# A change to a kernel

A Trainium2 kernel in Tile. Each change is traced through the code before it is run; then its result is given, and at the end why.

## The inputs

From the reference program:

~~~python
D_MODEL = 1024
BATCH = 1
SEQ = 256
DEPTH = 2
CTX_LEN = 256
GRID_W = 64
HEAD_DIM = 64
ROPE_BASE = 10000.0
EPS = 1e-6
BLOCK = 128
DIFF_HEADS = D_MODEL // (2 * HEAD_DIM)
DIFF_V_DIM = 2 * HEAD_DIM
HY_WIDTH = D_MODEL
HY_BANDS = 16
HY_EMB_DIM = 1 + 2 * HY_BANDS
HY_FF = 64
HY_FAST_DECAY = 0.3
HY_SLOW_DECAY = 1.5
HY_TARGET = 1e-2
SHORT_CONV = 3
SWA_Q_HEADS = D_MODEL // HEAD_DIM
SWA_KV_HEADS = 4
SWA_GROUP = SWA_Q_HEADS // SWA_KV_HEADS
WINDOW = 128
N_BRANCH = 3
N_EXPERTS = 16
D_EXPERT = 1024
CAPACITY_FACTOR = 2
IN_WIDTHS = (DIFF_HEADS * 2 * HEAD_DIM, DIFF_HEADS * 2 * HEAD_DIM, DIFF_HEADS * DIFF_V_DIM,
             3 * HY_WIDTH, SWA_Q_HEADS * HEAD_DIM, SWA_KV_HEADS * HEAD_DIM, SWA_KV_HEADS * HEAD_DIM,
             N_BRANCH * D_MODEL)
D_IN = sum(IN_WIDTHS)
kernel_name = "hybrid_diffattn_hyena_swa_ecmoe_dit"
_drawn_inputs = setup_inputs
def setup_inputs(seed: int = 0) -> dict:
    key = jax.random.key(seed)
    ks = jax.random.split(key, 28)
    D, L = D_MODEL, DEPTH
    def nrm(k, shape, s):
        return jax.random.normal(k, shape, jnp.float32) * s
    return {
        'x': nrm(ks[0], (BATCH, SEQ, D), 1.0),
        'c': nrm(ks[1], (BATCH, D), 1.0),
        'ctx': nrm(ks[2], (BATCH, CTX_LEN, D), 1.0),
        'c_ctx': nrm(ks[3], (D,), 1.0),
        'w_mod': nrm(ks[4], (L, D, 6 * D), 0.5 * D ** -0.5),
        'b_mod': nrm(ks[5], (L, 6 * D), 0.02),
        'norm1_g': 1.0 + nrm(ks[6], (L, D), 0.02),
        'norm2_g': 1.0 + nrm(ks[7], (L, D), 0.02),
        'w_in': nrm(ks[8], (L, D, D_IN), D ** -0.5),
        'diff_lambda': nrm(ks[9], (L, 4, HEAD_DIM), 0.1),
        'diff_subln_g': 1.0 + nrm(ks[10], (L, DIFF_V_DIM), 0.02),
        'hy_conv_w': nrm(ks[11], (L, SHORT_CONV, 3 * HY_WIDTH), SHORT_CONV ** -0.5),
        'hy_conv_b': nrm(ks[12], (L, 3 * HY_WIDTH), 0.02),
        'hy_ff_w1': nrm(ks[13], (L, HY_EMB_DIM, HY_FF), HY_EMB_DIM ** -0.5),
        'hy_ff_b1': nrm(ks[14], (L, HY_FF), 0.02),
        'hy_ff_w2': nrm(ks[15], (L, HY_FF, HY_FF), HY_FF ** -0.5),
        'hy_ff_b2': nrm(ks[16], (L, HY_FF), 0.02),
        'hy_ff_w3': nrm(ks[17], (L, HY_FF, 2 * HY_WIDTH), HY_FF ** -0.5),
        'hy_sin_freq': 1.0 + nrm(ks[18], (L, HY_FF), 0.02),
        'hy_bias': nrm(ks[19], (L, HY_WIDTH), 1.0),
        'swa_sink': nrm(ks[20], (L, SWA_Q_HEADS), 0.5),
        'w_branch': nrm(ks[21], (L, N_BRANCH, D, D), D ** -0.5),
        'w_out': nrm(ks[22], (L, D, D), D ** -0.5),
        'router_w': nrm(ks[23], (L, D, N_EXPERTS), D ** -0.5),
        'moe_w1': nrm(ks[24], (L, N_EXPERTS, D, D_EXPERT), D ** -0.5),
        'moe_w3': nrm(ks[25], (L, N_EXPERTS, D, D_EXPERT), D ** -0.5),
        'moe_w2': nrm(ks[26], (L, N_EXPERTS, D_EXPERT, D), D_EXPERT ** -0.5),
        'final_g': 1.0 + nrm(ks[27], (D,), 0.02),
    }
def setup_inputs(seed=0):
    import zlib
    import numpy as np
    out = dict(_drawn_inputs(seed))
    spreads = {}
    factors = {'norm1_g': 4.652,
     'norm2_g': 6.616,
     'diff_lambda': 6.986,
     'diff_subln_g': 64.0,
     'hy_conv_b': 4.914,
     'hy_ff_b1': 8.0,
     'hy_ff_b2': 8.0,
     'hy_sin_freq': 8.0,
     'swa_sink': 8.0,
     'final_g': 9.661}
    for name, (base, spread) in spreads.items():
        noise = np.random.default_rng([zlib.crc32(name.encode()), seed]).standard_normal(out[name].shape)
        drawn = base * np.exp(spread * noise) if base else spread * noise
        out[name] = __import__('jax').numpy.asarray(drawn.astype(out[name].dtype))
    for name, factor in factors.items():
        out[name] = (out[name] * factor).astype(out[name].dtype)
    return out
~~~

## The kernel

This version passes the check below. Parts that the changes do not touch are left out, as marked.

~~~python
import math
from collections import deque
from contextlib import ExitStack
import numpy as np
import concourse.bass as bass
import concourse.tile as tile
from concourse import mybir
from concourse._compat import with_exitstack
F32 = mybir.dt.float32
F32R = mybir.dt.float32r
BF = mybir.dt.bfloat16
I32 = mybir.dt.int32
# ... lines 13 to 15 left out
D = 1024
KT = 8
T = 256
L = 2
# ... lines 20 to 27 left out
O_DQ, O_DK, O_DV, O_HY, O_SQ, O_SK, O_SV, O_GT = 0, 1024, 2048, 3072, 6144, 7168, 7424, 7680
# ... lines 29 to 31 left out
BUFS = {"a16": 9, "a4": 8, "a2": 8, "a1": 3, "t": 24}
def constants():
    f = np.float32
    ident = np.eye(128, dtype=f)
    tok = np.arange(T)
    row = (tok // GRID_W).astype(f)
    col = (tok % GRID_W).astype(f)
    inv = np.power(f(10000.0), -np.arange(16, dtype=f) / f(16)).astype(f)
    ang = np.stack([row[:, None] * inv, col[:, None] * inv], axis=1).astype(np.float64)
    c, s = np.cos(ang), np.sin(ang)
    rc = np.stack([c, c], axis=2).reshape(T, HD).T
    rs = np.stack([-s, s], axis=2).reshape(T, HD).T
    ropec = np.concatenate([rc, rc], axis=0).astype(f)
    ropes = np.concatenate([rs, rs], axis=0).astype(f)
    iota1 = np.broadcast_to(np.arange(1, CAP + 1, dtype=f), (128, CAP))
    cst = np.concatenate([ident, ropec, ropes, iota1], axis=1)
    tri = (np.arange(128)[:, None] < np.arange(128)[None, :]).astype(f)
    q = np.arange(T)[:, None]
    k = np.arange(T)[None, :]
    msk = np.where(np.abs(k - q) <= WINDOW, 0.0, -1e30).astype(f)
    cst2 = np.concatenate([tri, msk[:128], msk[128:]], axis=1)
    t = np.arange(T, dtype=np.float64)
    w = (2.0 * np.arange(T) + 1.0) * math.pi / 512.0
    fc, fs = np.cos(t[:, None] * w[None, :]), np.sin(t[:, None] * w[None, :])
    dft = np.stack([fc, fs, fc.T / 256.0, fs.T / 256.0])
    dft = dft.reshape(4, 2, 128, 256).transpose(2, 0, 1, 3).astype(f)
    tl = np.linspace(0.0, 1.0, T, dtype=f)[:, None]
    wl = (f(2.0 * math.pi) * np.arange(T, dtype=f)[:, None] / f(T)).astype(f)
    fb = np.linspace(1e-4, 15, 16, dtype=f)[None, :]
    a = (fb * wl).astype(np.float64)
    emb = np.concatenate([tl.astype(np.float64), np.cos(a), -np.sin(a)], axis=-1).T.astype(f)
    dl = np.abs(np.linspace(math.log(1e-2) / 0.3, math.log(1e-2) / 1.5, D, dtype=f))
    dec = np.exp((-tl * dl).astype(np.float64)).astype(f)
    return {"cst": cst, "cst2": cst2, "dft": dft, "emb": emb, "dec": dec}
class Arena:
    def __init__(self):
        self.free = []
        self.owed = 0
    def grow(self, slab):
        for i in range(8):
            self.free.append((slab, i))
    def alloc(self, task=None):
        if task is not None:
            task.used += 1
            assert task.used <= task.need
            self.owed -= 1
        slab, i = self.free.pop(0)
        return Slot(self, task, slab, i)
class Slot:
    def __init__(self, arena, task, slab, i):
        self.arena, self.task, self.slab, self.i = arena, task, slab, i
        self.ap = slab[:, i, :]
    def v(self, *shape):
        n = int(np.prod(shape))
        ap = self.ap[:, 0:n]
        if len(shape) == 1:
            return ap
        names = "abcd"[:len(shape)]
        kw = {c: m for c, m in zip(names[1:], shape[1:])}
        return ap.rearrange(f"p ({' '.join(names)}) -> p {' '.join(names)}", **kw)
    def drop(self):
        self.arena.free.append((self.slab, self.i))
        if self.task is not None:
            self.task.used -= 1
            self.arena.owed += 1
# ... lines 97 to 140 stand in the diff
class Kernel:
    def __init__(self, ctx, tc, A, out, dbg=None, layers=L, stop=None):
        self.tc, self.nc, self.A, self.out, self.dbg = tc, tc.nc, A, out, dbg or {}
        self.layers, self.stop = layers, stop
        self.cnt = 0
        self.one = ctx.enter_context(tc.tile_pool(name="one", bufs=1))
        self.pool = ctx.enter_context(tc.tile_pool(name="rot", bufs=1))
        self.ps = ctx.enter_context(tc.tile_pool(name="ps", bufs=1, space=bass.MemoryType.PSUM))
# ... lines 149 to 155 stand in the diff
        self.cnt += 1
        return self.pool.tile(shape, dt, name=f"{name}_{self.cnt}", tag=tag, bufs=BUFS[tag])
    def keep(self, shape, dt=F32, name="k"):
        self.cnt += 1
        return self.one.tile(shape, dt, name=f"{name}_{self.cnt}")
    def bank(self, shape, tag="b"):
        self.cnt += 1
# ... lines 163 to 170 stand in the diff
        self.mm(out, ah, bl, False, False)
# ... lines 172 to 177 stand in the diff
    def vcopy(self, out, in_):
        self.nc.vector.tensor_copy(out, in_)
    def copy(self, out, in_):
        self.flip ^= 1
# ... lines 182 to 216 left out
    def setup(self):
# ... lines 218 to 227 left out
        xt = self.sb("a16", [128, 4, D], name="xtok")
# ... lines 229 to 232 left out
        self.modc = [self.keep([128, 6, KT, 2], name=f"mod{l}") for l in range(L)]
        self.mod_raw = {}
        for i in range(4):
            t = self.sb("a16", [128, 2, 2 * D], name="wm0")
# ... lines 237 to 241 left out
        for l in range(L):
# ... lines 243 to 245 left out
            for src in (A["b_mod"][l], A["norm1_g"][l], A["norm2_g"][l], A["hy_bias"][l], A["hy_conv_b"][l],
                        A["diff_subln_g"][l], A["final_g"]):
                v = src.rearrange("(k p) -> k p", p=128)
                n = v.shape[0]
# ... lines 250 to 252 left out
            rows.append((ra, rb, r))
# ... lines 254 to 277 left out
        self.sc = self.keep([128, KT, 32], name="sc")
        nc.vector.memset(self.sc, 0.0)
        for s in range(2):
            self.ts(self.sc[:, :, s], cT[:, s * 8:(s + 1) * 8], 0.5, None, OP.mult)
        xT = self.sb("a16", [128, KT, 512], name="xT")
# ... lines 283 to 303 left out
        for l in range(L):
# ... lines 305 to 311 left out
            self.prm.append(dict(bmod=q[:, 0:48], n1=q[:, 48:56], n2=q[:, 56:64], hyb=q[:, 64:72],
# ... lines 313 to 325 left out
        self.nlam = self.keep([128, L], name="nlam")
        self.gsub = self.keep([128, L], name="gsub")
        for l in range(L):
            li = 0.8 - 0.6 * math.exp(-0.3 * l)
# ... lines 330 to 339 stand in the diff
    def sq_add(self, pss, x, k, nt):
        sq = self.sb("a2", [128, nt * 128], name="sq")
        self.nc.scalar.activation(sq, x, AF.Square)
        for i in range(nt):
            self.mm(pss[:, i:i + 1], sq[:, i * 128:(i + 1) * 128], self.ones[:, 0:1], k == 0 and i == 0, k == KT - 1 and i == nt - 1)
    def bcast_rows(self, r, nt):
        p = self.bank([128, nt * 128])
        for i in range(nt):
            dg = self.sb("a1", [128, 128], name="dg")
            self.ts(dg, self.ident, r[:, i:i + 1], None, OP.mult)
            self.mm(p[:, i * 128:(i + 1) * 128], self.ones, dg, True, True)
        rb = self.sb("a2", [128, nt * 128], name="rb")
        self.vcopy(rb, p)
        return rb
    def mod_load(self, l, v, k):
# ... lines 355 to 374 stand in the diff
        o = self.modc[l][:, v].rearrange("p (c i) s -> p c i s", i=2)
# ... lines 376 to 382 stand in the diff
        self.stt(m, m, 1.0, g[:, :, None].to_broadcast([128, KT, 2]), OP.add, OP.mult)
    def mod_rest(self):
        for l, v in ((0, 2), (0, 3), (0, 4), (0, 5), (1, 0), (1, 1), (1, 2), (1, 3), (1, 4), (1, 5)):
            yield from self.mod_vec(l, v)
            if v in (1, 4):
                self.mod_G(l, v)
            if (l, v) == (0, 4):
                self.router_prep(0)
            if (l, v) == (1, 4):
                self.router_prep(1)
    def router_prep(self, l):
        if l == 0:
            self.gw, self.cr = {}, {}
        ns = 2 if l < L - 1 else 1
# ... lines 397 to 399 left out
        for s in range(ns):
            self.tt(gw[:, s], self.wr[:, l], self.modc[l][:, 4, :, s:s + 1].to_broadcast([128, KT, NE]), OP.mult)
            for k in range(KT):
                sh = self.sb("a1", [128, 128], name="shb")
                self.ts(sh, self.ones, self.modc[l][:, 3, k, s:s + 1], None, OP.mult)
                self.mm(p[:, s], sh, self.wr[:, l, k, :], k == 0, k == KT - 1)
        self.vcopy(cr, p)
        self.gw[l], self.cr[l] = gw, cr
    def dft_consts(self):
        t = self.sb("a16", [128, 2, 4, 2, 256], F32R, name="dfth")
# ... lines 410 to 414 left out
    def sin_layer(self, p, l, j):
# ... lines 416 to 422 left out
        c2 = float((np.array(2 * math.pi - c1, np.float32).view(np.uint32) & np.uint32(0xFFFFF000)).view(np.float32))
# ... lines 424 to 430 left out
    def filter(self, l):
        nc, A = self.nc, self.A
        emb = self.sb("a1", [33, 256], name="emb")
        nc.scalar.dma_start(emb, A["emb"])
        w12 = self.sb("a1", [64, 2, 64], name="w12")
        nc.scalar.dma_start(w12[0:33, 0], A["hy_ff_w1"][l])
# ... lines 437 to 448 stand in the diff
        def part(i):
            return fs[:, i, :].rearrange("p (a c) -> p a c", a=2)
        for hf in range(D // W):
            c0 = hf * W
            w3 = part(0)[0:64]
            nc.scalar.dma_start(w3, A["hy_ff_w3"][l].rearrange("f (d c) -> f d c", d=2)[:, :, c0:c0 + W])
            dec = part(1)
            nc.scalar.dma_start(dec, A["dec"].rearrange("(a p) c -> p a c", p=128)[:, :, c0:c0 + W])
            h = [part(2), part(3)]
            for tt in range(2):
                for d in range(2):
# ... lines 460 to 473 stand in the diff
            for j, op in enumerate((OP.add, OP.subtract)):
                hs = part(4 + j)
                if j == 0:
                    nc.vector.memset(h[1][0:1, 0, :], 0.0)
                self.tt(hs, h[0], h[1], op)
# ... lines 479 to 484 stand in the diff
                    for tt in range(2):
# ... lines 486 to 492 stand in the diff
        lo = self.sb("a16", [128, KT, nt], F32R, name="hlo")
        m = self.modc[l]
        for k in range(KT):
            x = self.sb("a2", [128, nt], name="hx")
# ... lines 497 to 515 left out
    def run_blocks(self, bl, nl, ahead=2):
        ns = 0
        for j, b in enumerate(bl):
            while ns < min(j + ahead, len(bl)):
# ... lines 520 to 522 left out
                    self.load_block(bl[nl])
                    nl += 1
            if b.pre:
                b.pre()
# ... lines 527 to 538 stand in the diff
        self.nc.vector.stream_shuffle(sh, v, mask=SWAP)
        self.tt(sh, sh, self.ropes, OP.mult, self.nc.gpsimd)
        self.tt(v, v, self.ropec, OP.mult)
        self.tt(v, v, sh, OP.add)
    def turn(self, w, task):
# ... lines 544 to 548 left out
        o = self.bg.arena.alloc(task)
# ... lines 550 to 552 left out
    def diff_task(self, l, h, q, k, vr, nq):
        return lambda task: self.diff_gen(task, l, h, q, k, vr, nq)
    def diff_gen(self, task, l, h, q, k, vr, nq):
        nc = self.nc
        ar = self.bg.arena
        p = self.bank([128, 4, 128])
        for i in range(4):
            self.tr(p[:, i], vr.ap[:, i * 128:(i + 1) * 128])
        vr.drop()
# ... lines 562 to 568 stand in the diff
            k0, n = (0, 512) if t < 2 else (256, 256)
            P, sm, nm = [], self.tiny(2), self.tiny(2)
            for m in range(2):
                p = self.bank([128, n])
                r = slice(m * 64, m * 64 + 64)
                self.mm(p, q.ap[r, t * 128:(t + 1) * 128], k.ap[r, k0:k0 + n], True, True)
                nc.vector.reduce_max(nm[:, m:m + 1], p, axis=AX.X, negate=True)
                e = ar.alloc(task)
                nc.scalar.activation(e.ap[:, 0:n], p, AF.Exp, bias=nm[:, m:m + 1], accum_out=sm[:, m:m + 1])
                P.append(e)
# ... lines 579 to 588 left out
        def pv(t, w):
            n, wt = w.n, w.v(w.n, 128)
            p = self.bank([128, 128])
            for i in range(n):
                self.mm(p, wt[:, i], vt[:, 4 - n + i], i == 0, i == n - 1)
            w.drop()
            self.vcopy(y[:, t], p)
# ... lines 596 to 634 stand in the diff
        nc = self.nc
        ar = self.bg.arena
        n = 512 if t < 2 else 256
        W = []
        for hh in range(2):
            hd = l * 16 + g * 8 + hh * 4 + m
            sk, nsk = self.sink[:, hd:hd + 1], self.nsink[:, hd:hd + 1]
            r = slice(hh * 64, hh * 64 + 64)
            qs = q.ap[r, t * 128:(t + 1) * 128]
            p = self.bank([128, n])
            if t < 2:
                self.mm(p[:, 0:256], self.identb, self.mask[:, t], True, False)
                self.mm(p[:, 0:256], qs, k[r, 0:256], False, True)
                self.mm(p[:, 256:512], qs, k[r, 256:512], True, True)
            else:
                self.mm(p, qs, k[r, 256:512], True, True)
# ... lines 651 to 653 left out
            w = ar.alloc(task)
            w.n = n // 128
            e = w.ap[:, 0:n]
            nc.scalar.activation(e, p, AF.Exp, bias=nm, accum_out=sm)
            nc.scalar.activation(es, sk, AF.Exp, bias=nm)
            self.tt(sm, sm, es, OP.add)
# ... lines 660 to 681 stand in the diff
        sl = self.bg.slot()
        u = sl.v(ns, 256)
        self.nc.scalar.activation(u, pv, AF.Identity, bias=b[:, ci:ci + 1], scale=w[:, 1, ci:ci + 1])
        self.stt(u[:, :, 1:], pv[:, :, :-1], w[:, 0, ci:ci + 1], u[:, :, 1:], OP.mult, OP.add)
        self.stt(u[:, :, :-1], pv[:, :, 1:], w[:, 2, ci:ci + 1], u[:, :, :-1], OP.mult, OP.add)
        return sl
    def hyena_task(self, l, c, u3, ns):
        return lambda task: self.hyena_gen(task, l, c, u3, ns)
    def hyena_gen(self, task, l, c, u3, ns):
        nc = self.nc
        ar = self.bg.arena
# ... lines 693 to 699 stand in the diff
                self.tr(p[:, tt, s], uv[:, s, tt * 128:(tt + 1) * 128])
        uh = self.sb("a2", [128, 2, ns * 128], F32R, name="uh")
        ul = self.sb("a2", [128, 2, ns * 128], F32R, name="ul")
# ... lines 703 to 709 stand in the diff
            p = self.bank([128, 2, ns * 128])
            for ft in range(2):
                sl = slice(ft * 128, (ft + 1) * 128)
# ... lines 713 to 719 stand in the diff
        for (ja, jb, op) in ((0, 1, OP.subtract), (1, 0, OP.add)):
            sa, sb = ar.alloc(task), ar.alloc(task)
            a, b = sa.v(2, ns, 128), sb.v(2, ns, 128)
            self.tt(a, U[0], Kb[ja], OP.mult)
            self.tt(b, U[1], Kb[jb], OP.mult)
            self.tt(a, a, b, op, nc.gpsimd)
            yh = self.sb("a2", [128, 2, ns, 128], F32R, name="yh")
            yl = self.sb("a2", [128, 2, ns, 128], F32R, name="yl")
            self.split(yh, yl, a)
# ... lines 729 to 735 stand in the diff
            for ft in range(2):
                for j in range(2):
                    yh, yl = Yc[j]
                    ch, cl = self.dft[2 + j]
                    self.mm3(p[:, s], (yh[:, ft, s], yl[:, ft, s]), (ch[:, ft], cl[:, ft]), n == 0, n == 3)
                    n += 1
        self.stt(uv, uv, self.prm[l]["hyb"][:, c:c + 1], p, OP.mult, OP.add)
# ... lines 743 to 749 stand in the diff
        nq = 4 if full else 2
        nt = nq * 128
        ns = nq // 2
        bl = []
        win = A["w_in"][l]
        st = {}
        def H():
            return self.h
        def add(srcs, hl, n, evac, pre=None):
            bl.append(Block(srcs, hl, n, evac, pre))
        def cols(w, c0, n=128):
            return [((slice(0, 128), slice(0, KT), slice(0, n)), w.rearrange("(k p) n -> p k n", p=128)[:, :, c0:c0 + n])]
        def newY(b):
            def f():
                self.Y[l, b] = self.sb("a16", [128, KT, nt], name="Y")
            return f
        def ev_q(key, n, scale):
            def f(p):
                r = self.bg.slot()
                self.acopy(r.ap[:, 0:n], p, scale=scale)
# ... lines 770 to 787 stand in the diff
                def ev_v(p, h=h):
# ... lines 789 to 802 stand in the diff
                    t = self.sb("a16", [128, 2, KT, nt], F32R, name="yb")
                    self.yb = (t[:, 0], t[:, 1])
                y = self.Y.pop((l, b))
                for k in range(KT):
                    self.split(self.yb[0][:, k], self.yb[1][:, k], y[:, k], nc.gpsimd if k % 2 else None)
            for j in range(KT):
                def ev_g(p):
                    g = self.bg.slot()
                    nc.scalar.activation(g.ap[:, 0:nt], p, AF.Tanh, scale=0.5)
                    st["g"] = g
# ... lines 813 to 818 stand in the diff
                    else:
                        self.stt(g, g, 1.0, p, OP.add, OP.mult)
                        self.tt(o, o, g, OP.add, nc.gpsimd)
                    sl.drop()
                add(cols(win, O_GT + b * D + j * 128), H, nt, ev_g, pre if j == 0 else None)
                w = A["w_branch"][l, b]
                if b < 2:
                    srcs = cols(w, j * 128)
                else:
                    v = w.rearrange("(g hh m d) n -> g hh d m n", g=2, hh=2, m=4)
                    srcs = [((slice(hh * 64, hh * 64 + 64), slice(g * 4, g * 4 + 4), slice(0, 128)),
                             v[g, hh][:, :, j * 128:(j + 1) * 128]) for g in range(2) for hh in range(2)]
                add(srcs, lambda: self.yb, nt, ev_b)
        def swa_in():
            for j in range(2):
                def ev_sv(p, j=j):
                    if j == 0:
                        self.svt = [self.sb("a2", [128, 4, 128], name="svt") for _ in range(2)]
                    vr = self.bg.slot()
# ... lines 838 to 842 left out
                    self.vcopy(self.svt[j], q)
                add(cols(win, O_SV + j * 128), H, 512, ev_sv)
            for g in range(2):
                def ev_sk(p, g=g):
# ... lines 847 to 849 left out
                    st["sk", g] = r
                add(cols(win, O_SK + g * 128), H, 512, ev_sk, newY(2) if g == 0 else None)
                for m in range(4):
                    def ev_s(p, g=g, m=m):
                        ev_q("sq", nt, 0.125)(p)
                        q = st.pop("sq")
                        for t in range(nq):
# ... lines 857 to 867 stand in the diff
                self.xT = self.sb("a16", [128, KT, 512], name="xT")
                nc.gpsimd.dma_start(self.xT, self.spill)
                self.mg = tuple(self.sb("a16", [128, KT, nt], F32R, name="mg") for _ in range(2))
            else:
                t = self.sb("a16", [128, 2, KT, nt], F32R, name="mg")
                self.mg = (t[:, 0], t[:, 1])
            for k in range(KT):
# ... lines 875 to 881 stand in the diff
                for s in range(ns):
                    sl = slice(s * 256, s * 256 + 256)
                    self.stt(self.xT[:, j, sl], p[:, sl], self.modc[l][:, 2, j, s:s + 1], self.xT[:, j, sl], OP.mult, OP.add)
                self.sq_add(self.pss, self.xT[:, j, 0:nt], j, nq)
            add(cols(A["w_out"][l], j * 128), lambda: self.mg, nt, ev_o, pre_out if j == 0 else None)
        return bl
    def moe(self, l):
        nc, A = self.nc, self.A
        nq = 4 if l < L - 1 else 2
        ns = nq // 2
        M = 32 * ns
        NC = 128 // M
        N = D // NC
        nf = N // 128
        mod = self.modc[l]
        chunks = []
        for e in range(NE):
            for n in ("moe_w1", "moe_w3", "moe_w2"):
                for hf in range(2):
                    chunks.append(A[n][l, e].rearrange("(k p) n -> p k n", p=128)[:, hf * 4:hf * 4 + 4, :])
        self.mw = []
        self.mused = 0
        def fill(room):
            while len(self.mw) < min(len(chunks), self.mused + room):
                t = self.sb("a16", [128, 4, D], name="mw")
                nc.sync.dma_start(t, chunks[len(self.mw)])
                self.mw.append(t)
        def body():
            xT = self.xT
            r = self.tiny(nq)
            self.rsqrt(r, self.pss[:, 0:nq], nq, 1.0 / D)
            p = self.bank([128, nq, NE])
            for t in range(nq):
                for k in range(KT):
                    self.mm(p[:, t], xT[:, k, t * 128:(t + 1) * 128], self.gw[l][:, t // 2, k], k == 0, k == KT - 1)
            aff = self.sb("a1", [128, 2, ns, NE], name="aff")
            for t in range(nq):
                self.stt(aff[:, t % 2, t // 2], p[:, t], r[:, t:t + 1], self.cr[l][:, t // 2], OP.mult, OP.add)
            mx = self.tiny(nq)
# ... lines 921 to 934 left out
            xr = [self.sb("a16", [128, nq, D], F32R, name="xr") for _ in range(2)] if l < L - 1 else None
            if xr is None:
                x2 = self.sb("a16", [128, 2, nq, D], F32R, name="xr")
                xr = [x2[:, 0], x2[:, 1]]
            todo = [(t, hf) for t in range(nq) for hf in range(2)]
            def xrow():
                t, hf = todo.pop(0)
# ... lines 942 to 948 left out
            for _ in range(4):
# ... lines 950 to 964 left out
            self.mm(p[:, 0], self.tri, mb16[:, 0], True, True)
            self.mm(p[:, 1], self.onesb, mb16[:, 0], True, False)
            self.mm(p[:, 1], self.tri, mb16[:, 1], False, True)
            self.stt(mt, p, 1.0, mt, OP.add, OP.mult)
            while todo:
                xrow()
            S = [self.sb("a4", [128, 2, 512], F32R, name="S") for _ in range(ns)]
# ... lines 972 to 978 left out
            def gather(g):
                xg[g] = [self.sb("a4", [128, 4, 4, M], name="xg") for _ in range(2)]
                for k2 in range(4):
                    p = self.bank([128, 2, ns, 128])
                    for kk in range(2):
                        k = k2 * 2 + kk
                        for s in range(ns):
                            for i in range(2):
                                for h in range(2):
                                    self.mm(p[:, kk, s], xr[h][:, s * 2 + i, k * 128:(k + 1) * 128],
                                            S[s][:, i, g * 128:(g + 1) * 128], i == 0 and h == 0, i == 1 and h == 1)
                    for kk in range(2):
                        k = k2 * 2 + kk
                        for s in range(ns):
                            o = xg[g][k // 4][:, k % 4, :, s * 32:s * 32 + 32]
                            v = p[:, kk, s].rearrange("p (e c) -> p e c", e=4)
                            if s == 0:
                                nc.scalar.activation(o, v, AF.Identity, bias=mod[:, 3, k, s:s + 1], scale=mod[:, 4, k, s:s + 1])
                            else:
                                self.ts(o, v, mod[:, 4, k, s:s + 1], mod[:, 3, k, s:s + 1], OP.mult, OP.add)
            def back(g):
                p = self.bank([128, nq, 128])
# ... lines 1001 to 1005 left out
                        self.tr(p[:, s * 2 + i], sg.rearrange("p e c -> p (e c)"))
                sgt[g] = self.sb("a2", [128, nq, 128], name="sgt")
                self.vcopy(sgt[g], p)
            def prod(out, st, ws):
# ... lines 1010 to 1017 stand in the diff
            def expert(e):
                g, j = divmod(e, 4)
                if j == 0:
                    yS[g] = [self.sb("a4", [128, D], name="yS") for _ in range(ns)]
                st = lambda k: xg[g][k // 4][:, k % 4, j, :]
                w = self.mw[6 * e:6 * e + 6]
                a = self.bank([128, N])
                prod(a, st, w[0:2])
                s1 = self.sb("a2", [128, N], name="s1")
                nc.scalar.activation(s1, a, AF.Silu)
                b = self.bank([128, N])
                w = self.mw[6 * e:6 * e + 6]
                prod(b, st, w[2:4])
# ... lines 1031 to 1036 left out
                y = self.bank([128, N], "d")
                w = self.mw[6 * e:6 * e + 6]
                prod(y, lambda k: aT[:, k % nf, (k // nf) * M:(k // nf + 1) * M], w[4:6])
                for c in range(NC):
                    for s in range(ns):
                        self.copy(yS[g][s][j * 32:(j + 1) * 32, c * N:(c + 1) * N], y[c * M + s * 32:c * M + s * 32 + 32, :])
            def scatter(g):
                for k in range(KT):
                    p = self.bank([128, ns, 256], "d")
                    for s in range(ns):
                        self.mm(p[:, s], yS[g][s][:, k * 128:(k + 1) * 128],
                                sgt[g][:, 2 * s:2 * s + 2].rearrange("p i t -> p (i t)"), True, True)
                        sl = slice(s * 256, s * 256 + 256)
                        self.stt(xT[:, k, sl], p[:, s], mod[:, 5, k, s:s + 1], xT[:, k, sl], OP.mult, OP.add)
                    if g == 3:
                        self.sq_add(self.pss, xT[:, k, 0:nq * 128], k, nq)
# ... lines 1053 to 1058 left out
            for e in range(NE):
# ... lines 1060 to 1063 left out
                if j == 2 and g < 3:
                    gather(g + 1)
                    back(g + 1)
                    if g == 2:
                        if l < L - 1:
                            self.dft_consts()
                            self.bg.add("filter", lambda task: self.filter(l + 1))
                        else:
# ... lines 1072 to 1078 stand in the diff
    def norm_next(self, l, nl):
        r = self.tiny(4)
        self.rsqrt(r, self.pss, 4, 1.0 / D)
        return self.bcast_rows(r, 4)
    def final(self):
# ... lines 1084 to 1089 left out
        for t in range(2):
            for hf in range(2):
# ... lines 1092 to 1095 left out
                if hf:
                    self.acopy(o, p, scale=r[:, t:t + 1])
                else:
                    self.ts(o, p, r[:, t:t + 1], None, OP.mult)
# ... lines 1100 to 1111 stand in the diff
            ev = last.evac
            def first(p, ev=ev, fill=fill):
                ev(p)
                fill(4)
            last.evac = first
# ... lines 1117 to 1130 left out
def kernel(**inputs):
# ... lines 1132 to 1135 left out
    for name, a in [(n, inputs[n]) for n in _INS] + list(constants().items()):
        a = np.ascontiguousarray(a)
        arrays[f"in_{name}_dram"] = a
        A[name] = nc.dram_tensor(f"in_{name}_dram", a.shape, mybir.dt.from_np(a.dtype), kind="ExternalInput").ap()
# ... lines 1140 to 1144 left out
~~~

## The check

Each version is built for the chip and then run in the instruction-level simulator with its race detector on. The run must end, and the outputs must be finite and agree with the reference within bounds. A version can fail by a data race, a semaphore race, a deadlock, NaN or inf, wrong values, a read of memory that it has not written, or a refusal by the build. The simulator fills memory that was never written with NaN and refuses most reads of bytes that still belong to an earlier tile. Tile gives a tile its slot at its first write; tiles of one tag take their slots in the order in which the code first writes them, while other ready work may be reordered; a deadlock over slots is found when the kernel is built.

## Change 1, to the kernel above

~~~diff
--- before.py
+++ after.py
@@ -97,44 +97,53 @@
 class Task:
     def __init__(self, group, gen, need):
         self.group, self.need, self.used = group, need, 0
+        self.ready = 0.0
         self.gen = gen(self)
 class Background:
-    def __init__(self, width=2):
+    def __init__(self, width=4, rate=0.8):
         self.wait, self.live = deque(), deque()
-        self.width = width
+        self.width, self.rate = width, rate
         self.credit = 0.0
+        self.now = 0.0
         self.arena = Arena()
     def add(self, group, gen, need=0):
         self.wait.append(Task(group, gen, need))
-    def step(self):
+    def start(self):
         ar = self.arena
         while self.wait and len(self.live) < self.width and \
                 len(ar.free) - ar.owed >= self.wait[0].need:
             t = self.wait.popleft()
             ar.owed += t.need
+            t.ready = self.now
             self.live.append(t)
-        assert self.live
-        t = self.live.popleft()
+    def step(self, t):
+        t0 = self.now
         try:
-            cost = next(t.gen)
+            t.ready = next(t.gen)
+            t.ready = self.now + t.ready
         except StopIteration:
             assert t.used == 0
-            ar.owed -= t.need
-            return 0.0
-        self.live.append(t)
-        return cost
+            self.arena.owed -= t.need
+            self.live.remove(t)
+        self.credit -= self.now - t0
+    def force(self):
+        self.start()
+        self.step(min(self.live, key=lambda t: t.ready))
     def pump(self, ns):
-        self.credit = min(self.credit + ns, 4000.0)
-        while self.credit > 0 and (self.live or self.wait):
-            self.credit -= self.step()
-        self.credit = min(self.credit, 2000.0)
+        self.credit = min(self.credit + ns * self.rate, 3000.0)
+        self.start()
+        if self.credit > 0:
+            for t in self.live:
+                if t.ready <= self.now:
+                    self.step(t)
+                    break
     def slot(self):
         while len(self.arena.free) - self.arena.owed < 1:
-            self.step()
+            self.force()
         return self.arena.alloc()
     def drain(self, group):
         while any(t.group == group for t in (*self.live, *self.wait)):
-            self.step()
+            self.force()
 class Block:
     def __init__(self, srcs, hl, n, evac, pre=None):
         self.srcs, self.hl, self.n, self.evac, self.pre = srcs, hl, n, evac, pre
@@ -149,7 +158,6 @@
         self.dram = ctx.enter_context(tc.tile_pool(name="scr", bufs=1, space=bass.MemoryType.DRAM))
         ctx.enter_context(tc.manual_schedule())
         self.bg = Background()
-        self.slow = Background(1)
         self.Y, self.K = {}, {}
         self.flip = 0
     def sb(self, tag, shape, dt=F32, name="w"):
@@ -163,8 +171,10 @@
         return self.ps.tile(shape, F32, name=f"p_{self.cnt}", tag=tag, bufs={"b": 5, "d": 2, "m": 1}[tag])
     def tiny(self, n, dt=F32):
         return self.sb("t", [128, n], dt, "t")
-    def mm(self, out, lhsT, rhs, start, stop):
-        self.nc.tensor.matmul(out, lhsT=lhsT, rhs=rhs, start=start, stop=stop)
+    def mm(self, out, lhsT, rhs, start, stop, tiles=1):
+        n = int(np.prod(out.shape[1:]))
+        self.bg.now += max(56.0, n * (1.67 if lhsT.dtype == F32 else 0.42)) / tiles
+        self.nc.tensor.matmul(out, lhsT=lhsT, rhs=rhs, start=start, stop=stop, skip_group_check=tiles > 1)
     def mm3(self, out, a, b, start, stop):
         (ah, al), (bh, bl) = a, b
         self.mm(out, ah, bh, start, False)
@@ -172,6 +182,7 @@
         self.mm(out, al, bh, False, stop)
     def tr(self, out, in_):
         n = in_.shape[0]
+        self.bg.now += 119.0
         self.nc.tensor.transpose(out, in_, self.ident[:n, :n])
     def acopy(self, out, in_, scale=1.0):
         self.nc.scalar.activation(out, in_, AF.Copy, scale=scale)
@@ -330,10 +341,9 @@
             self.stt(self.nlam[:, l:l + 1], ex[:, 2 * l + 1:2 * l + 2], -li, ex[:, 2 * l:2 * l + 1], OP.add, OP.subtract)
             self.ts(self.gsub[:, l:l + 1], self.prm[l]["subg"], 1.0 - li, None, OP.mult)
         self.dft_consts()
-        for _ in self.filter(0):
-            pass
+        self.bg.add("filter", lambda task: self.filter(0))
         for v in range(2):
-            for _ in self.mod_vec(0, v):
+            for _ in self.mod_vec(0, v, False):
                 pass
         self.mod_G(0, 1)
         return rb
@@ -355,20 +365,21 @@
         t = self.sb("a4", [128, D], name="wm")
         self.nc.sync.dma_start(t, self.A["w_mod"][l, k * 128:(k + 1) * 128, v * D:(v + 1) * D])
         self.mod_raw[l, v, k] = t
-    def mod_vec(self, l, v):
+    def mod_vec(self, l, v, pause=True):
         acc = self.bank([128, 256], "m")
         for k in range(KT):
             if (l, v, k) not in self.mod_raw:
                 self.mod_load(l, v, k)
-                yield 0.0
+                yield 4000.0
             w = self.mod_raw.pop((l, v, k))
             for c in range(4):
-                self.nc.tensor.matmul(acc[c * 32:(c + 1) * 32, :], lhsT=self.sc[:, k, :], rhs=w[:, c * 256:(c + 1) * 256],
-                                      start=k == 0, stop=k == KT - 1, skip_group_check=True)
-            yield 510.0
+                self.mm(acc[c * 32:(c + 1) * 32, :], self.sc[:, k, :], w[:, c * 256:(c + 1) * 256], k == 0, k == KT - 1, 4)
+            if pause:
+                yield 8000.0
         m = self.sb("a1", [128, 256], name="mrow")
         self.vcopy(m, acc)
-        yield 0.0
+        if pause:
+            yield 2000.0
         p = self.bank([128, 2, 4, 32])
         for i in range(2):
             self.tr(p[:, i].rearrange("p c j -> p (c j)"), m[:, i * 128:(i + 1) * 128])
@@ -376,7 +387,7 @@
         b = self.prm[l]["bmod"][:, v * 8:(v + 1) * 8].rearrange("p (c i) -> p c i", i=2)
         for i in range(2):
             self.tt(o[:, :, i, :], p[:, i, :, 0:2], b[:, :, i, None].to_broadcast([128, 4, 2]), OP.add)
-        yield 240.0
+        yield 0.0
     def mod_G(self, l, v):
         g = self.prm[l]["n1" if v == 1 else "n2"]
         m = self.modc[l][:, v]
@@ -437,12 +448,12 @@
         nc.scalar.dma_start(w12[:, 1], A["hy_ff_w2"][l])
         p = self.bank([128, 256])
         self.mm(p[0:64], w12[0:33, 0], emb, True, True)
-        yield 430.0
         z = self.sin_layer(p[0:64], l, 1)
+        yield 7000.0
         p = self.bank([128, 256])
         self.mm(p[0:64], w12[:, 1], z, True, True)
-        yield 430.0
         z = self.sin_layer(p[0:64], l, 2)
+        yield 7000.0
         K = self.sb("a16", [128, 2, 2, D], name="K")
         W = 256
         fs = self.sb("a16", [128, 8, 512], name="fs")
@@ -460,14 +471,14 @@
                     p = self.bank([128, W])
                     self.mm(p, z[:, tt * 128:(tt + 1) * 128], w3[:, d, :], True, True)
                     self.tt(h[d][:, tt, :], p, dec[:, tt, :], OP.mult)
-                yield 860.0
-            pn = self.bank([128, W], "m")
+                yield 3000.0
+            pn = self.bank([128, W])
             for i, (d, tt) in enumerate(((0, 0), (0, 1), (1, 0), (1, 1))):
                 ab = self.sb("a1", [128, W], name="ab")
                 nc.scalar.activation(ab, h[d][:, tt, :], AF.Abs)
                 self.mm(pn, self.ones, ab, i == 0, i == 3)
                 if i % 2:
-                    yield 860.0
+                    yield 2000.0
             rn = self.sb("a1", [128, W], name="rn")
             self.ts(rn, pn, EPS, None, OP.add)
             nc.vector.reciprocal(rn, rn)
@@ -479,6 +490,7 @@
                 hh = self.sb("a2", [128, 2, W], F32R, name="hh")
                 hl = self.sb("a2", [128, 2, W], F32R, name="hl")
                 self.split(hh, hl, hs)
+                yield 3000.0
                 dh, dl = self.dft[j]
                 for ft in range(2):
                     p = self.bank([128, W])
@@ -486,7 +498,7 @@
                         sl = slice(ft * 128, (ft + 1) * 128)
                         self.mm3(p, (dh[:, tt, sl], dl[:, tt, sl]), (hh[:, tt], hl[:, tt]), tt == 0, tt == 1)
                     self.tt(K[:, j, ft, c0:c0 + W], p, rn, OP.mult)
-                    yield 690.0
+                    yield 0.0
         self.K[l] = K
     def make_h(self, rb, l, nt=512):
         hi = self.sb("a16", [128, KT, nt], F32R, name="hhi")
@@ -527,12 +539,12 @@
             hi, lo = b.hl()
             p = self.bank([128, b.n], "d")
             for k in range(KT):
+                t0 = self.bg.now
                 self.mm3(p, (b.wh[:, k], b.wl[:, k]), (hi[:, k, 0:b.n], lo[:, k, 0:b.n]), k == 0, k == KT - 1)
-                if k == 3:
-                    self.bg.pump(self.rate * b.n / 512)
+                if k < KT - 1:
+                    self.bg.pump(self.bg.now - t0)
             b.evac(p)
-            self.bg.pump(self.rate * b.n / 512)
-            self.slow.pump(300.0)
+            self.bg.pump(self.bg.now - t0)
     def rope(self, raw, n=256):
         v = raw[:, 0:n]
         sh = self.sb("a1", [128, n], name="sh")
@@ -562,7 +574,7 @@
         vs = ar.alloc(task)
         vt = vs.v(4, 128)
         self.vcopy(vt, p)
-        yield 480.0
+        yield 2500.0
         y = self.sb("a2", [128, nq, 128], name="yd")
         ss = self.tiny(4)
         def scores(t):
@@ -596,39 +608,39 @@
             jk = self.sb("a1", [128, 128], name="jk")
             nc.scalar.activation(jk, y[:, t], AF.Square, accum_out=ss[:, t:t + 1])
         w0 = scores(0)
-        yield 1700.0
+        yield 2500.0
         w1 = scores(1)
-        yield 1700.0
+        yield 2500.0
         w0 = self.turn(w0, task)
-        yield 480.0
+        yield 2500.0
         w1 = self.turn(w1, task)
         pv(0, w0)
-        yield 1340.0
+        yield 2000.0
         if nq == 4:
             w0 = scores(2)
             pv(1, w1)
-            yield 1700.0
+            yield 1000.0
             w1 = scores(3)
-            yield 860.0
+            yield 4000.0
             w0 = self.turn(w0, task)
             w1 = self.turn(w1, task)
-            yield 480.0
+            yield 2500.0
             pv(2, w0)
             pv(3, w1)
         else:
             pv(1, w1)
         for z in (q, k, vs):
             z.drop()
-        yield 860.0
+        yield 2000.0
         r = self.tiny(4)
         self.rsqrt(r[:, :nq], ss[:, :nq], nq, 1.0 / 128)
         self.tt(y, y, r[:, :nq, None].to_broadcast([128, nq, 128]), OP.mult)
-        yield 0.0
+        yield 4000.0
         p = self.bank([128, nq * 128])
         for i in range(nq):
             self.tr(p[:, i * 128:(i + 1) * 128], y[:, i])
         self.acopy(self.Y[l, 0][:, h], p, scale=self.gsub[:, l:l + 1])
-        yield 120.0 * nq
+        yield 0.0
     def swa_task(self, l, g, m, q, k, t, last):
         return lambda task: self.swa_gen(task, l, g, m, q, k, t, last)
     def swa_gen(self, task, l, g, m, q, k, t, last):
@@ -660,22 +672,22 @@
             nc.vector.reciprocal(es, sm)
             self.ts(e, e, es, None, OP.mult)
             W.append(w)
-            yield 970.0 if t < 2 else 430.0
+            yield 500.0 if hh == 0 else 4000.0
         if last:
             q.drop()
         n //= 128
         for hh in range(2):
             W[hh] = self.turn(W[hh], task)
-        yield 240.0 * n
+        yield 2500.0
         p = self.bank([128, 128])
         for i in range(n):
             for hh in range(2):
-                nc.tensor.matmul(p[hh * 64:hh * 64 + 64], lhsT=self.svt[g][:, 4 - n + i, hh * 64:hh * 64 + 64],
-                                 rhs=W[hh].v(n, 128)[:, i], start=i == 0, stop=i == n - 1, skip_group_check=True)
+                self.mm(p[hh * 64:hh * 64 + 64], self.svt[g][:, 4 - n + i, hh * 64:hh * 64 + 64],
+                        W[hh].v(n, 128)[:, i], i == 0, i == n - 1, 2)
         for w in W:
             w.drop()
         self.vcopy(self.Y[l, 2][:, g * 4 + m, t * 128:(t + 1) * 128], p)
-        yield 230.0 * n
+        yield 0.0
     def conv(self, l, p, ci, ns):
         w, b = self.prm[l]["cw"], self.prm[l]["cb"]
         pv = p.rearrange("p (s t) -> p s t", s=ns)
@@ -693,7 +705,7 @@
         x0, uv, v = [z.v(ns, 256) for z in u3]
         self.tt(uv, uv, v, OP.mult, nc.gpsimd)
         u3[2].drop()
-        yield 0.0
+        yield 4000.0
         p = self.bank([128, 2, ns, 128])
         for tt in range(2):
             for s in range(ns):
@@ -703,7 +715,7 @@
         pf = p.rearrange("p a s c -> p a (s c)")
         self.acopy(uh, pf)
         self.tt(ul, pf, uh.bitcast(F32), OP.subtract)
-        yield 240.0 * ns
+        yield 2500.0
         U = []
         for j in range(2):
             dh, dl = self.dft[j]
@@ -713,7 +725,6 @@
                 for tt in range(2):
                     self.mm3(p[:, ft], (dh[:, tt, sl], dl[:, tt, sl]), (uh[:, tt], ul[:, tt]), tt == 0, tt == 1)
             U.append(p.rearrange("p f (s c) -> p f s c", s=ns))
-            yield 700.0 * ns
         K = self.K[l]
         Kb = [K[:, j, :, None, c * 128:(c + 1) * 128].to_broadcast([128, 2, ns, 128]) for j in range(2)]
         Yc = []
@@ -729,7 +740,7 @@
             sa.drop()
             sb.drop()
             Yc.append((yh, yl))
-            yield 0.0
+        yield 8000.0
         p = self.bank([128, ns, 256])
         for s in range(ns):
             n = 0
@@ -743,7 +754,7 @@
         self.tt(self.Y[l, 1][:, c].rearrange("p (s t) -> p s t", s=ns), uv, x0, OP.mult, nc.gpsimd)
         u3[0].drop()
         u3[1].drop()
-        yield 1400.0 * ns
+        yield 0.0
     def mixer(self, l):
         nc, A = self.nc, self.A
         full = l < L - 1
@@ -770,18 +781,20 @@
                 self.rope(r.ap)
                 st[key] = r
             return f
+        def pre_hy():
+            self.bg.drain("filter")
+            newY(1)()
+        def pre_diff():
+            newY(0)()
+            for _ in range(2):
+                self.bg.arena.grow(self.sb("a16", [128, 8, 512], name="arena"))
         def hyena_in():
             for c in range(KT):
-                def pre_hy():
-                    newY(1)()
-                    self.bg.arena = Arena()
-                    for _ in range(2):
-                        self.bg.arena.grow(self.sb("a16", [128, 8, 512], name="arena"))
                 for j in range(3):
                     def ev_c(p, c=c, j=j):
                         st["u", j] = self.conv(l, p, j * 8 + c, ns)
                         if j == 2:
-                            self.bg.add("hy", self.hyena_task(l, c, [st.pop(("u", i)) for i in range(3)], ns), 2)
+                            self.bg.add("hy", self.hyena_task(l, c, [st.pop(("u", i)) for i in range(3)], ns), 4)
                     add(cols(win, O_HY + j * D + c * 128), H, nt, ev_c, pre_hy if c == 0 and j == 0 else None)
         def diff_in():
             for h in range(NH):
@@ -789,14 +802,12 @@
                     vr = self.bg.slot()
                     self.acopy(vr.ap, p)
                     self.bg.add("diff", self.diff_task(l, h, st.pop("q"), st.pop("k"), vr, nq), 4)
-                add(cols(win, O_DQ + h * 128), H, nt, ev_q("q", nt, 0.125), newY(0) if h == 0 else None)
+                add(cols(win, O_DQ + h * 128), H, nt, ev_q("q", nt, 0.125), pre_diff if h == 0 else None)
                 add(cols(win, O_DK + h * 128), H, 512, ev_q("k", 512, 1.0))
                 add(cols(win, O_DV + h * 128), H, 512, ev_v)
         def branch(b, first, group):
             def pre():
                 self.bg.drain(group)
-                if first:
-                    self.merged = self.sb("a16", [128, KT, nt], name="merged")
                 if full:
                     self.yb = tuple(self.sb("a16", [128, KT, nt], F32R, name="yb") for _ in range(2))
                 else:
@@ -813,6 +824,8 @@
                 def ev_b(p, j=j):
                     sl = st.pop("g")
                     g = sl.ap[:, 0:nt]
+                    if first and j == 0:
+                        self.merged = self.sb("a16", [128, KT, nt], name="merged")
                     o = self.merged[:, j]
                     if first:
                         self.stt(o, g, 1.0, p, OP.add, OP.mult)
@@ -857,11 +870,11 @@
                             self.bg.add("swa", self.swa_task(l, g, m, q, st["sk", g], t, t == nq - 1), 2)
                     add([((slice(0, 128), slice(0, KT), slice(hh * 64, hh * 64 + 64)),
                           cols(win, O_SQ + (g * 8 + hh * 4 + m) * 64, 64)[0][1]) for hh in range(2)], H, nt, ev_s)
+        diff_in()
         hyena_in()
-        diff_in()
-        branch(1, True, "hy")
         swa_in()
-        branch(0, False, "diff")
+        branch(0, True, "diff")
+        branch(1, False, "hy")
         branch(2, False, "swa")
         def pre_out():
             if full:
@@ -875,7 +888,9 @@
                 hi, lo, m = self.mg[0][:, k], self.mg[1][:, k], self.merged[:, k]
                 self.acopy(hi, m, scale=0.5)
                 self.stt(lo, m, 0.5, hi.bitcast(F32), OP.mult, OP.subtract)
-            self.slow.drain("mod")
+            self.bg.drain("mod")
+            assert not self.bg.live and not self.bg.wait
+            self.bg.arena = Arena()
             self.pss = self.bank([128, 4], "m")
         for j in range(KT):
             def ev_o(p, j=j):
@@ -1010,8 +1025,7 @@
                 for k in range(KT):
                     w = ws[k // 4]
                     for c in range(NC):
-                        nc.tensor.matmul(out[c * M:(c + 1) * M, :], lhsT=st(k), rhs=w[:, k % 4, c * N:(c + 1) * N],
-                                         start=k == 0, stop=k == KT - 1, skip_group_check=True)
+                        self.mm(out[c * M:(c + 1) * M, :], st(k), w[:, k % 4, c * N:(c + 1) * N], k == 0, k == KT - 1, NC)
                     if k % 4 == 3:
                         self.mused += 1
                         fill(room)
@@ -1072,7 +1086,8 @@
                             room = 7
                 if j == 3:
                     scatter(g)
-                self.bg.pump(6000.0)
+                for _ in range(3):
+                    self.bg.pump(2000.0)
                 if e == NE - 2:
                     self.bg.drain("filter")
         return fill, body
@@ -1100,12 +1115,11 @@
                 nc.sync.dma_start(self.out[0, t * 128:(t + 1) * 128, hf * 512:(hf + 1) * 512], o)
     def run(self):
         self.mod_raw = {}
-        self.rate = 1300.0
         bl = self.mixer(0)
         rb = self.setup()
         nl = self.prefetch(bl)
         self.make_h(rb, 0)
-        self.slow.add("mod", lambda task: self.mod_rest())
+        self.bg.add("mod", lambda task: self.mod_rest())
         for l in range(L):
             fill, body = self.moe(l)
             last = bl[-KT]
~~~

### Trace

Step 1. Inventory in diff order.
- `Background`: one queue replaces `bg` and `slow`; width 4, a clock `now`, per-task `ready`, one step per pump.
- `mm`, `tr`: add to `bg.now`; `skip_group_check=tiles > 1`.
- `setup`: `filter(0)` is queued rather than run; `mod_vec(..., False)` skips most pauses.
- `mod_vec`: bank "m" and `mrow` (a1), new yields.
- `filter`: `pn` moves from tag "m" to "b"; yields moved.
- `run_blocks`: pumps after each k.
- `diff_gen`, `swa_gen`, `hyena_gen`: yields changed, one yield between the transforms removed.
- `mixer`: `pre_hy`, `pre_diff`, hyena need 2 to 4, order diff, hyena, swa, then branches 0, 1, 2; `merged` created later (a16).
- `pre_out`: drains "mod", asserts an empty queue, new `Arena`.
- `moe`: `prod` through `mm`; three pumps of 2000.
- `run`: mod joins `bg`.

Step 2. Scheduler. `start` admits the head while fewer than 4 tasks are live and `len(ar.free) - ar.owed >= need`. `step` removes a finished task from `self.live`; `pump` iterates over that deque but breaks right after the step, so the mutation is harmless. `force` takes `min` of `live`; can it be empty? A live diff task reserves 3 input slots plus 4 = 7. Two make 14 of 16; the next head takes q and k, and the request for `vr` forces until one ends. Then 16-7-3 = 6 >= 4, so the third starts. Swa has at most 8 q slots held, 8 of 16, and needs 2. A head can always start once live tasks end.

Step 3. Use before creation. `mixer(0)` only builds blocks. The first block is now DQ h=0, whose `pre_diff` grows the arena before `ev_q` calls `bg.slot()`. `self.K[0]` is set at the end of `filter`; `pre_hy` drains "filter" before any hyena task exists. `self.bg` is built in `__init__` ahead of every `mm`. `merged` is made under `if first and j == 0` before `self.merged[:, j]`, and branch(0, True) comes first. In moe the arena is empty: 0 - 0 >= 0 admits `filter(1)`.

Step 4. Final assert. Groups: filter (drained in `pre_hy` or at `NE - 2`), diff, hy and swa (each drained by its branch), mod. After `drain("mod")` both queues are empty, so the assert holds and no live slot belongs to the old arena.

Step 5. PSUM. Tags: 5 + 2 + 1 = 8 banks. Tag "m": `mod_vec` holds `acc` across yields. `pn` in "m" would have collided with it now that both run in the mixer; it is in "b". `pss` takes "m" after the mod drain. Banks of "b" held across yields: only `pn`, since U[0], U[1] and each `p` now end inside one step. Gather and back use one bank at a time. Worst inside a hyena step is `pn` plus three, within 5. Long-lived `xT` among rotating `mw` shows that slots are not a strict ring.

Step 6. Accumulation groups. `mod_vec` writes four quadrants, with the same start and stop values and skip true as before. `prod` has NC = 2 or 4, swa 2; all keep skip. Plain calls pass False. `pn` has its own bank, so another group's start bit cannot clear it.

Step 7. a16, layer 0, 9 slots. Diff phase: hhi, hlo, dfth, K, fs, Y0, two arenas = 8. After the filter, fs goes; Y1 gives 8, Y2 gives 9. Branch 0 then writes two `yb` tiles while Y0 is still read: hhi, hlo, arenas 2, Y0, Y1, Y2, yb 2 = 9 only if dfth and K are released. Does anything drain "hy" before? No: only "diff" is drained there. The margin is by amount of work. One hyena task at ns=2 costs 476 + 2580 + 2580 = 5.6 us; three blocks give 3*5160*0.8 = 12.4 us of credit. After the last hyena add there are 12 swa blocks, about 62 us, and `pump` scans `live` in order, so hyena goes ahead of swa. Its waits sum to 14.5 us. It ends well before branch 0. Then Y0 frees and `merged` makes 9.

Step 8. a16, layer 1. xT stays live: hhi, hlo, xT, dfth, K, Y0, Y1, arenas 2 = 9. Y2 would be the tenth. Its slot is taken at its first write, the `vcopy` ending the first swa task. From the last hyena add to that swa add are three 512 blocks and one 256 block, about 18 us, then swa's own 0.5 + 4 + 2.5 us. Hyena at ns=1 needs 14.5 us of waits and 2.9 us of work, with pump steps of about 0.65 us: roughly 18 us against 25 us. The margin is real but not enforced by a drain. Then hhi, hlo, xT, arenas 2, Y0, Y1, Y2, yb = 9.

Step 9. a2, 8 buffers. A hyena task holds 4 (`yh`, `yl` twice) over `yield 8000.0`. Need 4 plus two to three inputs allows only two live. Layer 1 adds one every 7.7 us of main work plus about 2.9 us of background, so spacing exceeds 8 us. One holding 4, svt 2 and another's `uh`, `ul` make 8. The filter holds `hh`, `hl`; two diffs hold `y` each: 4. Tight, though no certain overflow follows.

Step 10. a1, 3 buffers. Held across yields: `w12`, `rn`, `mrow`. `rn` with `mrow` leaves one for `sh` or `jk`. The tag of `z` from `sin_layer` is left out; if it were a1, `z`, `rn` and `mrow` could fill all three for about 2 us, near 100 us into layer 0. This cannot be settled from the printed lines.

Step 11. Values. The branch sum only swaps its first two terms. In moe the filter gets a few steps and `drain("filter")` finishes it before layer 1. Semaphores and cross-engine order remain generated from tile accesses. `tt` on gpsimd still sees SBUF operands only.

Step 12. Weighing. No certain fault appears. If one exists, it is a slot deadlock at build: first a1 in layer 0, then Y2 in layer 1. The riskiest new access is the first write of Y2 with nine a16 tiles possibly live; it is closed by hyena's place ahead of swa in `for t in self.live` and the time between them. The forecast is a pass.

Verdict before the run: it passes the check (chance of passing: 71 in 100).

### Result

The version passed the check.

## Why change 1 passed

A near version deadlocked:

~~~text
DeadlockException: Deadlock detected!
Tile p_150_685 (needed by I-688, InstMatmult from kernel.py::177) is waiting for a slot of tag 'm' of pool 'ps' (bufs=1); all of that tag's slots are held by p_114_504.
If the tiles on a line above must be live at the same time, raise bufs= for their tag or give some of them another tag.
  line 1155, in kernel: with tile.TileContext(nc) as tc:
~~~

From that version to this one:

~~~diff
--- before.py
+++ after.py
@@ -473,5 +473,5 @@
                     self.tt(h[d][:, tt, :], p, dec[:, tt, :], OP.mult)
                 yield 3000.0
-            pn = self.bank([128, W], "m")
+            pn = self.bank([128, W])
             for i, (d, tt) in enumerate(((0, 0), (0, 1), (1, 0), (1, 1))):
                 ab = self.sb("a1", [128, W], name="ab")
~~~

Both `acc = self.bank([128, 256], "m")` in `mod_vec` and `pn` in `filter` keep a bank across yields, and tag "m" has one slot (`"m": 1`). Before the change `filter(0)` ran to its end inside `setup`, and "mod" was added afterwards. `filter(1)` came after `self.slow.drain("mod")`. The two never overlapped.

The change puts both generators in one `Background` of width 4. `pump` can step one while the other is paused, and `pre_hy` drains "filter" only after the diff blocks. `pn = self.bank([128, W])` keeps this safe: `pn` takes one of five "b" slots, and `acc` alone holds "m".

The near version differs only by `"m"` on that line. Its message says `p_150_685`, needed by a matmul, waits for tag 'm' while `p_114_504` holds it. The tiles are likely `pn` waiting and `acc` holding, since "mod" opens `acc` while the filter waits out its 7000 yields. The holder's remaining matmuls and its `vcopy` are then traced after the waiting matmul. The message gives the slot rule; the code gives the overlap. The build stopped, so no program reached a chip.

The trace in hindsight. The forecast was right. Step 5 decided it: with both generators running in the mixer, `pn` in "m" would have met `acc`. The same step is false in "Worst inside a hyena step is `pn` plus three": `pre_hy` drains "filter" before any hyena task is added, and the largest hyena step holds two banks, U[0] and U[1]. Step 2 is also false where the request for `vr` "forces until one ends": `vr.drop()` stands in the first step of `diff_gen`, so a live diff task then accounts for 6 slots, and one such step is enough to free a slot. Its conclusion that a head can always start is unharmed.

The pass settles the slot doubts of steps 7, 8 and 9 for this build. Step 8's margin recounts correctly, 3 × 5.16 + 2.58 ≈ 18 us and 2.9 us of work, but it is model time, with no drain behind it. Step 10 rested on the left-out tag of `z`. Its "near 100 us" fits the first `mrow`, after 8 × (4 + 8) = 96 us of yields in "mod", but nothing printed shows that `rn` is held at that moment. Step 12 ranked a1 and Y2 first, while the near run failed on tag "m".

To carry over. When generators that once ran apart are put in one interleaving queue, list every tile each holds across a yield by pool tag, and compare the sum with that tag's bufs, starting with tags of one slot.
